# A change to a kernel

A Trainium2 kernel in raw Bass. Each change is traced through the code before it is run; then its result is given, and at the end why.

## The inputs

From the reference program:

~~~python
D_MODEL = 1024
BATCH = 1
SEQ = 128
DEPTH = 1
DEC_BATCH = 1
DEC_SEQ = 512
PAST_LEN = 128
GRID_W = 64
N_HEADS = 8
KV_HEADS = 2
HEAD_DIM = 128
Q_GROUP = N_HEADS // KV_HEADS
ATTN_WIDTH = N_HEADS * HEAD_DIM
KV_WIDTH = KV_HEADS * HEAD_DIM
WINDOW = 128
BLOCK = 128
ROPE_BASE = 10000.0
ROPE_AXIS_FREQS = HEAD_DIM // 4
LRU_WIDTH = 1024
LRU_BLOCKS = 8
LRU_BLOCK_W = LRU_WIDTH // LRU_BLOCKS
LRU_C = 8.0
CONV_W = 4
CONV_PAD_LEFT = 2
PEER_HEADS = 8
N_KEYS = 128
N_EXPERTS = N_KEYS * N_KEYS
PK_DIM = 256
PK_HALF = PK_DIM // 2
PEER_TOPK = 16
PEER_CHUNK = 128
NORM_EPS = 1e-6
NEG_INF = -1e30
IN_COLS = ATTN_WIDTH + 2 * KV_WIDTH + 2 * LRU_WIDTH + 2 * D_MODEL
IN_SPLITS = (ATTN_WIDTH,
             ATTN_WIDTH + KV_WIDTH,
             ATTN_WIDTH + 2 * KV_WIDTH,
             ATTN_WIDTH + 2 * KV_WIDTH + LRU_WIDTH,
             ATTN_WIDTH + 2 * KV_WIDTH + 2 * LRU_WIDTH,
             ATTN_WIDTH + 2 * KV_WIDTH + 2 * LRU_WIDTH + D_MODEL)
~~~

The reference program's inputs, by name, type and shape:

~~~text
x_prompt: float32 [1, 128, 1024]
x_sample: float32 [1, 512, 1024]
c: float32 [1, 1024]
cache_k: float32 [1, 1, 128, 2, 128]
cache_v: float32 [1, 1, 128, 2, 128]
state_h_fwd: float32 [1, 1, 1024]
state_h_bwd: float32 [1, 1, 1024]
c_ctx: float32 [1024]
norm_attn_g: float32 [1, 1024]
norm_ffn_g: float32 [1, 1024]
final_g: float32 [1024]
w_ada: float32 [1, 1024, 6144]
b_ada: float32 [1, 6144]
w_in: float32 [1, 1024, 5632]
attn_sink: float32 [1, 8]
conv_w: float32 [1, 4, 1024]
conv_b: float32 [1, 1024]
lru_w_a: float32 [1, 2, 8, 128, 128]
lru_b_a: float32 [1, 2, 1024]
lru_w_i: float32 [1, 2, 8, 128, 128]
lru_b_i: float32 [1, 2, 1024]
lru_lambda: float32 [1, 2, 1024]
w_attn_o: float32 [1, 1024, 1024]
w_rnn_o: float32 [1, 1024, 1024]
w_out: float32 [1, 1024, 1024]
peer_w_q: float32 [1, 1024, 2048]
peer_keys: float32 [1, 8, 2, 128, 128]
peer_u: float32 [1, 16384, 1024]
peer_v: float32 [1, 16384, 1024]
~~~

## The kernel

This version passes the check below. Parts that the changes do not touch are left out, as marked.

~~~python
from contextlib import ExitStack
import concourse.bass as bass
from concourse import mybir
ALU = mybir.AluOpType
ACT = mybir.ActivationFunctionType
AX_X = mybir.AxisListType.X
F32 = mybir.dt.float32
U32 = mybir.dt.uint32
P = 128
GELU_C = 0.044715
GELU_S = 0.7978845608028654
NEG_BIG = -3.0e38
class Chain:
    def __init__(self, eng, sem):
        self.eng, self.sem, self.n = eng, sem, 0
    def mark(self, ins):
        self.n += 1
        ins.then_inc(self.sem, 1)
        return self.n
    def wait(self, n=None):
        self.eng.wait_ge(self.sem, self.n if n is None else n)
    def link(self, ins):
        self.mark(ins)
        self.wait()
def hybrid_step(nc, ins, outs, ada_scratch):
    y_prompt, y_sample, new_k, new_v, new_hf, new_hb = outs
    D = ins["w_in"].shape[1]
    KD = D // P
    HD = ins["cache_k"].shape[-1]
    NKV = ins["cache_k"].shape[-2]
    NH = ins["attn_sink"].shape[-1]
    G = NH // NKV
    KVW = NKV * HD
    LB = ins["lru_w_a"].shape[2]
    HP = ins["peer_keys"].shape[1] * 2
    PH = HP // 2
    NKEY = ins["peer_keys"].shape[3]
    TOPK = 16
    SLOTS = PH * TOPK
    EPS = 1e-6
    SCALE = float(HD) ** -0.5
    TC = 256
# ... lines 43 to 49 left out
    NT = [n // P for n in TOK]
    CH0 = [0, NT[0]]
    NCH = sum(NT)
    PHASES = (0, 1)
    CTX = TOK[1]
# ... lines 55 to 150 left out
    WR = 4
# ... lines 152 to 155 left out
    tile(("keys",), ("keys", HP // 4 - 1))
# ... lines 157 to 189 left out
    slot = {key: i % WR for i, key in enumerate(tiles)}
    fill = {key: i // WR + 1 for i, key in enumerate(tiles)}
    def tile_source(key):
# ... lines 193 to 196 left out
        else:
            ph, what, i = (*key, 0)[:3]
            w_in = ins["w_in"][0]
            w, c = {
                "xr": (w_in, C_XR + i * P), "xg": (w_in, C_XG + i * P),
                "gr": (w_in, C_GR + i * P), "ga": (w_in, C_GA + i * P),
                "k": (w_in, C_K), "v": (w_in, C_V), "q": (w_in, C_Q + i * P),
                "ro": (ins["w_rnn_o"][0], i * P), "ao": (ins["w_attn_o"][0], i * P),
# ... lines 205 to 235 stand in the diff
        def sb(name, shape, dt=F32):
            return ctx.enter_context(nc.sbuf_tensor(name, shape, dt))
        def sem(name):
# ... lines 239 to 255 stand in the diff
        def wk(i, n=1):
            return work[:, i * N1:(i + n) * N1]
        xc = [wk(0), wk(1)]
        lt, la, le, lth, lti = ([wk(2 + 2 * i), wk(3 + 2 * i)] for i in range(5))
        sm_pair = [wk(4 * i, 4).rearrange("p (h n) -> p h n", h=G) for i in range(2)]
        pT = [wk(8), wk(9)]
        o_sb = [wk(10), wk(11)]
# ... lines 263 to 267 left out
        diag = work[:, 0:DIAGS * P].rearrange("p (i n) -> p i n", i=DIAGS)
        cut = wk(2)[:, 0:P]
        scores_now = [wk(2)[:, (1 + i) * P:(2 + i) * P] for i in range(2)]
        cand = wk(4, 4)
        hot = wk(8, 4)
# ... lines 273 to 275 left out
        x_all = sb("x_all", [P, NCH, D])
        h2_all = sb("h2_all", [P, NCH, D])
        ada_late = {2: h2_all[0:2, C1 + 1:C1 + 3, :], 5: h2_all[0:2, C1:C1 + 1, :]}
        attn = sb("attn", [P, NKV * (N1 + P) + (NT[1] + 1) * KVW + 2 * N1 + 7 * P])
        at_v = NKV * (N1 + P)
        at_cos = at_v + (NT[1] + 1) * KVW
        at_mask = at_cos + 2 * N1
        kT = attn[:, 0:at_v].rearrange("p (h n) -> p h n", h=NKV)
        v_sb = attn[:, at_v:at_cos].rearrange("p (t n) -> p t n", n=KVW)
# ... lines 285 to 291 stand in the diff
        mod_rows = sb("mod_rows", [4 * KD, P])
        mod_b = sb("mod_b", [P, 2, KD])
        mod_a = sb("mod_a", [P, 2, KD])
        gf_row = sb("gf_row", [P, 2, D])
        final_row = sb("final_row", [P, D])
        sink = sb("sink", [P, NH])
        silu_t = sb("silu_t", [P, 2 * KD])
# ... lines 299 to 307 left out
        eidx = sb("eidx", [P, NCH, SLOTS], U32)
        gw = sb("gw", [P, NCH, SLOTS])
        iota16 = sb("iota16", [P, TOPK])
        best = sb("best", [P, 3, SLOTS])
        pos = sb("pos", [P, 3, SLOTS], U32)
        sel = sb("sel", [P, 4, SLOTS])
        it_f = sb("it_f", [P, HP, TOPK])
        sred = sb("sred", [P, 2, PH])
        dots = sb("dots", [P, SLOTS])
        gel = sb("gel", [P, SLOTS])
        ring0_more = sb("ring0_more", [P, 2, D])
# ... lines 319 to 330 stand in the diff
        def ps(key):
            return psum[bank[key]]
        bank_full = [sem(f"bank_full{b}") for b in range(8)]
        bank_free = [sem(f"bank_free{b}") for b in range(8)]
        tile_full = [sem(f"tile_full{s}") for s in range(WR)]
        act_chain, dve_chain = sem("act_chain"), sem("dve_chain")
        act_stage, dve_stage, pe_stage = sem("act_stage"), sem("dve_stage"), sem("pe_stage")
        consts_in, vrows_in, kctx_in, bada_in, x_in, rows_in, final_in, lru_in = map(
            sem, ("consts_in", "vrows_in", "kctx_in", "bada_in", "x_in", "rows_in", "final_in", "lru_in"))
        ada_saved, mod_in = sem("ada_saved"), sem("mod_in")
        vcols_ready, silu_half, silu_ready, ada_ready = map(
            sem, ("vcols_ready", "silu_half", "silu_ready", "ada_ready"))
        lam_abs, lam_exp = sem("lam_abs"), sem("lam_exp")
# ... lines 344 to 349 left out
        neg_ready, prob_ready, o_part, o_ready, attn_ready = map(
            sem, ("neg_ready", "prob_ready", "o_part", "o_ready", "attn_ready"))
        pT_ready = [sem("pT_even_ready"), sem("pT_odd_ready")]
        pq_ready = sem("pq_ready")
        state_ready, state_turned = sem("state_ready"), sem("state_turned")
        soft_ready, route_ready = sem("soft_ready"), sem("route_ready")
        bestdiff = sem("bestdiff")
        row_in = [sem(f"row_in{r}") for r in range(RING)]
        row0_in = [sem(f"row0_in{r}") for r in range(RING0)]
        slot0_used, sums0_done = sem("slot0_used"), sem("sums0_done")
        row_used = {"vector": sem("vector_row_used"), "tensor": sem("tensor_row_used")}
        head_ready, score_ready, topk_done, tiles_left = map(
            sem, ("head_ready", "score_ready", "topk_done", "tiles_left"))
# ... lines 363 to 373 stand in the diff
            return NT[0] + t if ph == 0 else 2 * NT[0] + NT[1] + t
        o_units = [(ph, "o", q) for ph in PHASES for q in quads(ph)]
        ot_units = [(ph, "ot", q) for ph in PHASES for q in quads(ph)]
# ... lines 377 to 382 left out
        def _(sp_):
# ... lines 384 to 402 left out
                dst = keys_tile if key == ("keys",) else w_tile[slot[key]]
                sp_.dma_start(dst, tile_source(key)).then_inc(tile_full[slot[key]], 16)
            load_tile(("keys",))
# ... lines 406 to 436 left out
            for ph in PHASES:
                lo = tiles.index((0, "xr", 0)) + 1 if ph == 0 else tiles.index((1, "xr", 0))
                hi = tiles.index((1, "xr", 0)) if ph == 0 else len(tiles)
                for key in tiles[lo:hi]:
# ... lines 441 to 451 left out
                    if key == (ph, "out", 0):
# ... lines 453 to 455 left out
                        for row, c in ((gate_row, 2), (scale_row, 4), (shift_row, 3)):
                            sp_.dma_start(row, ada_scratch[ph, c * D:(c + 1) * D].partition_broadcast(P)).then_inc(rows_in, 16)
                        sp_.dma_start(ffn_row, ins["norm_ffn_g"][0].partition_broadcast(P)).then_inc(rows_in, 16)
                    load_tile(key)
                    if key == (0, "ga", 0):
                        sp_.wait_ge(v_ready, 2)
                        sp_.dma_start(new_k[0, 0].rearrange("s h d -> s (h d)"), ktok[:, :]).then_inc(saved, 16)
                        sp_.dma_start(new_v[0, 0].rearrange("s h d -> s (h d)"), v_sb[:, 0, :]).then_inc(saved, 16)
                        sp_.wait_ge(saved, 32)
            sp_.wait_ge(sums0_done, 1)
            sp_.dma_start(gf_row[:, 1, :], ada_scratch[1, 5 * D:6 * D].partition_broadcast(P)).then_inc(final_in, 16)
            sp_.dma_start(final_row[:, :], ins["final_g"].partition_broadcast(P)).then_inc(final_in, 16)
# ... lines 468 to 477 stand in the diff
            todo = list(order)
            stage = [0]
            def open_unit(key):
                assert todo.pop(0) == key, key
# ... lines 482 to 484 left out
            def close_unit(key, last):
                last.then_inc(bank_full[bank[key]], 1)
            def arrived(key):
                pe.wait_ge(tile_full[slot[key]], 16 * fill[key])
# ... lines 489 to 501 left out
            close_unit(("vcols",), nc.tensor.transpose(u[:, 0:P], vrows[:, :], ident[:, :]))
            arrived(("keys",))
            for i in range(HP // 4):
                u = open_unit(("keys", i))
                for k in range(4):
                    last = nc.tensor.transpose(u[:, k * P:(k + 1) * P], keys_tile[:, 4 * i + k, :], ident[:, :])
# ... lines 508 to 510 left out
            for kv in range(NKV):
                last = nc.tensor.transpose(u[:, kv * P:(kv + 1) * P], ktok[:, kv * P:(kv + 1) * P], ident[:, :])
# ... lines 513 to 515 left out
            def adaln(n):
                w = arrived(("ada", n))
                u = open_unit(("ada", n))
                for k in range(KD):
                    last = nc.tensor.matmul(u[0:2, 0:TC], cond[:, k, :], w[:, k, :], start=(k == 0), stop=(k == KD - 1))
# ... lines 521 to 527 left out
            for ph in PHASES:
                N = TOK[ph]
                def feature_unit(key, w, col, src, n=N):
                    u = open_unit(key)
                    for k in range(KD):
                        last = nc.tensor.matmul(u[:, 0:n], w[:, k, col:col + P], src[:, k, 0:n],
                                                start=(k == 0), stop=(k == KD - 1))
                    close_unit(key, last)
                def norm1(ph):
                    for t in range(NT[ph]):
                        pe.wait_ge(xn_ready, var1(ph, t) + 1)
                        for i in range(2):
                            u = open_unit((ph, "xt", t, i))
                            for k in range(4):
                                last = nc.tensor.transpose(u[:, k * P:(k + 1) * P],
# ... lines 543 to 620 left out
                def turn_values(i):
                    q = qs[i]
                    Q = NKV * CH0[ph] + i
# ... lines 624 to 630 left out
                for i, q in enumerate(qs):
                    n, kv = q
                    Q = NKV * CH0[ph] + i
# ... lines 634 to 640 left out
                    def values(h):
                        pe.wait_ge(pT_ready[h % 2], G // 2 * Q + h // 2 + 1)
                        for i_, b in enumerate(blocks):
                            last = nc.tensor.matmul(o[:, h * P:(h + 1) * P], pT[h % 2][:, i_ * P:(i_ + 1) * P],
# ... lines 645 to 650 left out
                    for h in range(G):
# ... lines 652 to 654 left out
                        for i_ in range(len(blocks)):
                            last = nc.tensor.transpose(u[:, i_ * P:(i_ + 1) * P],
# ... lines 657 to 672 left out
                def turn_h2(t):
                    pe.wait_ge(xn_ready, var2(ph, t) + 1)
                    for i in range(2):
                        u = open_unit((ph, "h2", t, i))
                        for k in range(4):
                            f = (4 * i + k) * P
                            last = nc.tensor.transpose(u[:, k * P:(k + 1) * P], h2_all[:, CH0[ph] + t, f:f + P], ident[:, :])
                        close_unit((ph, "h2", t, i), last)
                for t in range(NT[ph]):
                    for n in range(D // TC):
# ... lines 683 to 685 left out
                        for k in range(KD):
                            last = nc.tensor.matmul(u[:, 0:TC], mixT[:, k, t * P:(t + 1) * P], w[:, k, :],
# ... lines 688 to 695 left out
                def scores(hp):
                    pe.wait_ge(pq_ready, HP * ph + hp + 1)
                    u = open_unit((ph, "sc", hp))
                    for t in range(NT[ph]):
                        last = nc.tensor.matmul(u[:, t * P:(t + 1) * P], pq_sb[hp % 2][:, t * P:(t + 1) * P],
# ... lines 701 to 709 left out
                scores(HP - 1)
                if ph:
                    pe.drain().then_inc(tiles_left, 1)
                if ph == 0:
                    pe.wait_ge(state_ready, 2 * LB)
# ... lines 715 to 734 stand in the diff
            stage = [0]
            def full(key):
                act.wait_ge(bank_full[bank[key]], use[key])
                return ps(key)
            def end_stage():
                stage[0] += 1
                act.drain().then_inc(act_stage, 1)
                act.wait_ge(pe_stage, stage[0])
                act.wait_ge(dve_stage, stage[0])
            def run(out, in_, func, **kw):
                return nc.scalar.activation(out, in_, func, **kw)
# ... lines 746 to 753 left out
            chain.wait()
            act.drain().then_inc(bank_free[bank[("kctx",)]], 1)
            act.drain().then_inc(bank_free[bank[("vcols",)]], 1)
            end_stage()
            def soft(c):
                act.wait_ge(bestdiff, c + 1)
                run(best[:, 1, :], best[:, 1, :], ACT.Exp).then_inc(soft_ready, 1)
            def gelu_dots(c):
                act.wait_ge(dots_ready, c + 1)
                run(gel[:, :], dots[:, :], ACT.Square).then_inc(gsq_ready, 1)
                act.wait_ge(gcub_ready, c + 1)
# ... lines 765 to 774 stand in the diff
                def norm1(ph):
                    for t in range(NT[ph]):
                        v = var1(ph, t)
                        act.wait_ge(var_ready, v + 1)
                        run(nrm[:, v, 2:3], nrm[:, v, 1:2], ACT.Sqrt).then_inc(std_ready, 1)
                    for t in range(NT[ph]):
                        for i in range(2):
                            u = full((ph, "xt", t, i))
                            for k in range(4):
                                f = 4 * i + k
                                last = run(hT[:, f, t * P:(t + 1) * P], u[:, k * P:(k + 1) * P], ACT.Identity,
                                           scale=mod_a[:, ph, f:f + 1], bias=mod_b[:, ph, f:f + 1])
                            last.then_inc(bank_free[bank[(ph, "xt", t, i)]], 1)
# ... lines 788 to 849 left out
                def exps(i):
                    Q = NKV * CH0[ph] + i
# ... lines 852 to 860 left out
                for i, q in enumerate(qs):
                    n, kv = q
                    Q = NKV * CH0[ph] + i
# ... lines 864 to 902 left out
                for hp in range(HP):
# ... lines 904 to 907 left out
                    chain.link(run(pq_sb[hp % 2][:, 0:N], u[:, 0:N], ACT.Identity))
                    act.drain().then_inc(bank_free[bank[(ph, "pq", hp)]], 1)
                    act.drain().then_inc(pq_ready, 1)
                    if ph and hp:
                        spread(hp - 1)
                if ph:
                    spread(HP - 1)
# ... lines 915 to 946 stand in the diff
            chain = Chain(dve, dve_chain)
            link, mark = chain.link, chain.mark
            stage = [0]
# ... lines 950 to 952 left out
            def free(key):
                dve.drain().then_inc(bank_free[bank[key]], 1)
            def end_stage():
                stage[0] += 1
                dve.drain().then_inc(dve_stage, 1)
# ... lines 958 to 999 left out
            def add_bias(n):
# ... lines 1001 to 1004 left out
                else:
                    at, c = (C1, n - 5 * per_c) if n in ada_topk else (C1 + 1 + (n // per_c - 2), n % per_c)
# ... lines 1007 to 1021 left out
            def serve(n):
                for _ in range(n):
# ... lines 1024 to 1031 left out
                    else:
                        a_, w_ = acc0[s_ % 2], gw[:, 0, s_ - SLOTS:s_ - SLOTS + 1]
                        if s_ < SLOTS + 2:
                            V.tensor_scalar(a_, ring0[r], w_, None, ALU.mult).then_inc(slot0_used, 1)
                        else:
                            dve.wait_ge(slot0_used, RING0 + s_ - 1)
# ... lines 1038 to 1043 stand in the diff
                    if by[turn] != "vector":
                        continue
                    r = slot_of[turn]
                    if table == "u":
                        if c not in x_waited:
# ... lines 1049 to 1063 stand in the diff
                    serve(SLOTS)
                    dve.wait_ge(slot0_used, RING0 + SLOTS)
                    gelu0[0] = True
                dve.drain().then_inc(dots_ready, 1)
                dve.wait_ge(gsq_ready, c + 1)
                V.scalar_tensor_tensor(gel[:, :], gel[:, :], 1.0 / GELU_C, dots[:, :], ALU.add, ALU.mult)\
                    .then_inc(gcub_ready, 1)
                dve.wait_ge(gt_ready, c + 1)
                link(V.scalar_tensor_tensor(gel[:, :], gel[:, :], 1.0, dots[:, :], ALU.add, ALU.mult))
                link(V.scalar_tensor_tensor(gw[:, c, :], gw[:, c, :], 0.5, gel[:, :], ALU.mult, ALU.mult))
            def add_sums(c, acc_):
                x = x_all[:, c, :]
                link(V.tensor_tensor(acc_[0], acc_[0], acc_[1], ALU.add))
                link(V.tensor_tensor(acc_[0], acc_[0], gf_row[:, 0 if c < NT[0] else 1, :], ALU.mult))
                link(V.tensor_tensor(x, x, acc_[0], ALU.add))
            def final(c, scratch):
# ... lines 1080 to 1089 stand in the diff
                shape = [P, TOPK, TOPK]
                link(V.tensor_tensor(s.rearrange("p (i j) -> p i j", i=TOPK), tv[:, 0, :].unsqueeze(2).to_broadcast(shape),
                                     tv[:, 1, :].unsqueeze(1).to_broadcast(shape), ALU.add))
                v0, v1 = (best[:, 0, h * TOPK + 8 * i:h * TOPK + 8 * (i + 1)] for i in range(2))
                p0, p1 = (pos[:, 0, h * TOPK + 8 * i:h * TOPK + 8 * (i + 1)] for i in range(2))
# ... lines 1095 to 1104 left out
            def experts(c, h0, h1):
                nh = h1 - h0
                S = slice(h0 * TOPK, h1 * TOPK)
# ... lines 1108 to 1114 left out
                for s in range(2):
                    at = sel[:, s, S].rearrange("p (h k) -> p h k", h=nh)
# ... lines 1117 to 1120 left out
            def ids(c, h0, h1):
                S = slice(h0 * TOPK, h1 * TOPK)
# ... lines 1123 to 1140 left out
            def route(c, piece):
                if piece < PH:
                    for hp in (2 * piece, 2 * piece + 1):
                        topk(c - C1, hp, late2[:, hp, :] if c == C1 + 1 else late34[:, c - C1 - 2, hp, :])
                    best_sums(c, piece)
                    return
                if piece == PH:
                    best_diffs(c)
                h = 2 * (piece - PH)
                experts(c, h, h + 2)
                ids(c, h, h + 2)
                if piece == PIECES - 1:
                    routed(c)
            dve.wait_ge(x_in, 32)
            for ph in PHASES:
                N = TOK[ph]
# ... lines 1157 to 1264 left out
                def soft(q):
                    n = q[0]
                    kv = q[1]
                    Q = NKV * CH0[ph] + quads(ph).index(q)
                    W = P if ph == 0 else (min(n + 1, NT[ph] - 1) - max(n - 1, 0) + 2) * P
                    for h in range(G):
                        u = full((ph, "s", q, h))
                        sm = sm_pair[Q % 2]
                        if ph == 0:
                            mark(V.tensor_scalar(sm[:, h, 0:W], u[:, 0:W], SCALE, None, ALU.mult))
                        else:
                            m0 = 1 if n == 0 else 0 if n < NT[ph] - 1 else 4
                            mk = mask[:, m0:m0 + W // P, :].rearrange("p i n -> p (i n)")
                            mark(V.scalar_tensor_tensor(sm[:, h, 0:W], u[:, 0:W], SCALE, mk, ALU.mult, ALU.add))
                        free((ph, "s", q, h))
                    chain.wait()
                    link(V.tensor_reduce(q_max[:, Q, :], sm[:, :, 0:W], AX_X, ALU.max))
                    sk = sink[:, kv * G:(kv + 1) * G]
                    link(V.tensor_tensor(q_max[:, Q, :], q_max[:, Q, :], sk, ALU.max))
                    link(V.tensor_tensor(q_dif[:, Q, :], sk, q_max[:, Q, :], ALU.subtract))
                    link(V.tensor_scalar(q_neg[:, Q, :], q_max[:, Q, :], -1.0, None, ALU.mult))
                    dve.drain().then_inc(neg_ready, 1)
                soft(qs[0])
                for i, q in enumerate(qs):
                    Q = NKV * CH0[ph] + i
# ... lines 1290 to 1355 left out
                if ph == 0:
# ... lines 1357 to 1359 left out
                    dve.drain().then_inc(state_turned, 1)
                end_stage()
                if ph == 0:
# ... lines 1363 to 1409 stand in the diff
            def fetch(table, c, k, dst, landed):
                g.indirect_dma_start(dst, None, ins["peer_" + table][0],
                                     bass.IndirectOffsetOnAxis(ap=eidx[:, c, k:k + 1], axis=0)).then_inc(landed, 16)
            pool.wait_ge(head_ready, PH)
            for n in range(2 * SLOTS):
                r = n % RING0
                pool.wait_ge(slot0_used, n + 1)
                fetch("u" if n < SLOTS else "v", 0, n % SLOTS, ring0[r], row0_in[r])
            pool.wait_ge(slot0_used, RING0 + 2 * SLOTS)
            for turn, (table, c, k) in enumerate(turns):
                r, before = slot_of[turn], held_before[turn]
                if table == "u" and k % TOPK == 0:
# ... lines 1422 to 1427 stand in the diff
_INS = ['x_prompt', 'x_sample', 'c', 'cache_k', 'cache_v', 'state_h_fwd', 'state_h_bwd', 'c_ctx', 'norm_attn_g',
        'norm_ffn_g', 'final_g', 'w_ada', 'b_ada', 'w_in', 'attn_sink', 'conv_w', 'conv_b', 'lru_w_a', 'lru_b_a',
        'lru_w_i', 'lru_b_i', 'lru_lambda', 'w_attn_o', 'w_rnn_o', 'w_out', 'peer_w_q', 'peer_keys', 'peer_u',
        'peer_v']
_OUTS = [((1, 128, 1024), 'float32'), ((1, 512, 1024), 'float32'), ((1, 1, 128, 2, 128), 'float32'),
         ((1, 1, 128, 2, 128), 'float32'), ((1, 1, 1024), 'float32'), ((1, 1, 1024), 'float32')]
def _constants(np, tokens, head_dim, block, grid_w, topk):
    freqs = head_dim // 4
    rows = tokens // grid_w
# ... lines 1437 to 1442 left out
    before = np.where(k >= q, 0.0, -1e30).astype(np.float32)
    after = np.where(k <= q, 0.0, -1e30).astype(np.float32)
# ... lines 1445 to 1451 left out
def kernel(**inputs):
# ... lines 1453 to 1457 left out
    arrays, ins, outs = {}, {}, []
    given = {name: _np.ascontiguousarray(inputs[name]) for name in _INS}
    given.update(_constants(_np, 512, 128, 128, 64, 16))
    for name, a in given.items():
        arrays[f"in_{name}_dram"] = a
        ins[name] = nc.dram_tensor(f"in_{name}_dram", a.shape, _mybir.dt.from_np(a.dtype), kind="ExternalInput").ap()
    for i, (shape, dtype) in enumerate(_OUTS):
        dt = _mybir.dt.from_np(_np.dtype(dtype))
        outs.append(nc.dram_tensor(f"out_{i}_dram", shape, dt, kind="ExternalOutput").ap())
    scratch = nc.dram_tensor("ada_scratch", (2, 6144), _mybir.dt.float32, kind="Internal").ap()
# ... lines 1468 to 1470 left out
~~~

## The check

Each version is built for the chip and then run in the instruction-level simulator with its race detector on. The run must end, and the outputs must be finite and agree with the reference within bounds. A version can fail by a data race, a semaphore race, a deadlock, NaN or inf, wrong values, a read of memory that it has not written, or a refusal by the build. The simulator fills memory that was never written with NaN and refuses most reads of bytes that still belong to an earlier tile. The race detector takes semaphore waits and drains, with what follows from them, as order. Queue order serves between TensorE's matmuls and transposes, except in the row-tile case below; on another engine it does not order a compute instruction's write after an earlier compute instruction's read, whatever the distance. It also counts as data races, when nothing orders them, two engines on one PSUM bank and 32-partition quadrant, reads included; two matmuls from different row tiles of one tiling mode into one bank and quadrant; and two Pool instructions in which different Q7 cores both read or both write the same 16 partitions, the cores being counted from each operand's start partition. A wait on an engine's compute instruction covers its earlier compute instructions. Most reads of SBUF or PSUM bytes last written under another tensor's name are refused, padding included.

## Change 1, to the kernel above

~~~diff
--- before.py
+++ after.py
@@ -205,31 +205,54 @@
                 "out": (ins["w_out"][0], i * TC), "pq": (ins["peer_w_q"][0], i * P),
             }[what]
         return w.rearrange("(k p) n -> p k n", p=P)[:, :, c:c + TC]
-    RING = 18
+    RING = 17
     C1 = CH0[1]
-    steps = [[("u", C1)]] + [[("u", c + 1), ("v", c)] for c in range(C1, NCH - 1)] + [[("v", NCH - 1)]]
+    DENSE = (C1, C1 + 1)
+    C3, C4 = C1 + 2, C1 + 3
+    steps = [[("u", C1)], [("u", C1 + 1)], [("u", C3)], [("u", C4), ("v", C3)], [("v", C4)]]
     DIAGS = 4
-    SOFT_AT = 96
     PIECES = PH + 4
     EARLY_SLOTS, EARLY = 6, 36
     EARLY_ROWS = 2
+    BUILD = 4
+    HOTS = 2 * BUILD
+    BUILDS = SLOTS // BUILD
+    STAGE = 16
+    QI = NKEY // 4
+    V_SLOTS, V_FIRST = 5, 3
+    ALONE = 24
     turns = [(*step[n % len(step)], n // len(step)) for step in steps for n in range(len(step) * SLOTS)]
+    step_start = [sum(len(step) for step in steps[:i]) * SLOTS for i in range(len(steps))]
     taken = {"vector": 0, "tensor": 0}
     by, count_after = [], []
     for table, c, k in turns:
-        by.append("tensor" if table == "v" and (c < NCH - 1 or k % 2 == 0) else "vector")
+        by.append("tensor" if table == "v" and c == C4 and k >= ALONE and k % 2 == 0 else "vector")
         taken[by[-1]] += 1
         count_after.append(taken[by[-1]])
-    slot_of = [n % EARLY_SLOTS for n in range(EARLY)]
-    slot_of += [(EARLY_SLOTS + n) % RING for n in range(len(turns) - EARLY)]
-    held_before, fills, landings = [], [0] * RING, []
+    def open_slots(turn):
+        if turn < EARLY:
+            return range(EARLY_SLOTS)
+        if turn < step_start[2]:
+            return range(10)
+        if turn < step_start[3]:
+            return [*range(6), 10]
+        if turn < step_start[4] + ALONE:
+            return [*range(6), *range(10, RING)]
+        return range(RING)
+    slot_of, held_before, fills, landings = [], [], [0] * RING, []
     holder = [None] * RING
-    for n, r in enumerate(slot_of):
+    for n in range(len(turns)):
+        r = min(open_slots(n), key=lambda q: -1 if holder[q] is None else holder[q])
+        slot_of.append(r)
         held_before.append(holder[r])
         holder[r] = n
         fills[r] += 1
         landings.append(16 * fills[r])
     last_by_tensor = {c: k for (table, c, k), b in zip(turns, by) if b == "tensor"}
+    first_by_tensor = ALONE
+    sum_rows = {c: [n for n, (table, c_, k) in enumerate(turns) if table == "v" and c_ == c and by[n] == "vector"]
+                for c in (C3, C4)}
+    finals = [0, C3, *DENSE, C4]
     RING0 = 5
     assert NT[0] == 1
     with ExitStack() as ctx:
@@ -239,17 +262,19 @@
             return ctx.enter_context(nc.semaphore(name))
         N1 = TOK[1]
         TILE = KD * TC
-        big = sb("big", [P, WR * TILE + 2 * KD * N1])
-        w_tile = [big[:, s * TILE:(s + 1) * TILE].rearrange("p (k n) -> p k n", k=KD) for s in range(WR)]
-        keys_tile = big[:, slot[("keys",)] * TILE:(slot[("keys",)] + 1) * TILE].rearrange("p (i d) -> p i d", i=HP)
-        o_h = WR * TILE
+        o_h, o_w = 0, 2 * KD * N1
+        o_keys = o_w + WR * TILE
+        o_mix = o_keys + HP * NKEY
+        big = sb("big", [P, o_mix + KD * N1])
+        w_tile = [big[:, o_w + s * TILE:o_w + (s + 1) * TILE].rearrange("p (k n) -> p k n", k=KD) for s in range(WR)]
+        keys_tile = w_tile[slot[("keys",)]].rearrange("p k n -> p (k n)").rearrange("p (i d) -> p i d", i=HP)
         hT = big[:, o_h:o_h + KD * N1].rearrange("p (k n) -> p k n", k=KD)
         featT = big[:, o_h + KD * N1:o_h + 2 * KD * N1].rearrange("p (k n) -> p k n", k=KD)
-        mix_region = sb("mix_region", [P, KD * N1])
+        mix_region = big[:, o_mix:o_mix + KD * N1]
         mixT = mix_region[:, :].rearrange("p (k n) -> p k n", k=KD)
         lru_w = mix_region[:, :].rearrange("p (w n e) -> p w n e", w=4, n=LB)
-        top_v = mix_region[:, 0:4 * HP * TOPK].rearrange("p (t h k) -> p t h k", t=4, h=HP)
-        top_i = mix_region[:, 4 * HP * TOPK:8 * HP * TOPK].bitcast(U32).rearrange("p (t h k) -> p t h k", t=4, h=HP)
+        top_v = mix_region[:, 2 * D:2 * D + 4 * HP * TOPK].rearrange("p (t h k) -> p t h k", t=4, h=HP)
+        top_i = mix_region[:, 2 * D + 4 * HP * TOPK:2 * D + 8 * HP * TOPK].bitcast(U32).rearrange("p (t h k) -> p t h k", t=4, h=HP)
         acc = [mix_region[:, (2 + i) * D:(3 + i) * D] for i in range(2)]
         assert 8 * HP * TOPK <= 2 * D
         work = sb("work", [P, 12 * N1])
@@ -285,7 +310,7 @@
         cos_sb, sin_sb = attn[:, at_cos:at_cos + N1], attn[:, at_cos + N1:at_mask]
         mask = attn[:, at_mask:at_mask + 7 * P].rearrange("p (i n) -> p i n", n=P)
         ktok = sb("ktok", [P, KVW])
-        keysT = sb("keysT", [P, HP, NKEY])
+        keysT = big[:, o_keys:o_keys + HP * NKEY].rearrange("p (i n) -> p i n", i=HP)
         ident = sb("ident", [P, P])
         vrows = sb("vrows", [P, P])
         vcols = sb("vcols", [P, P])
@@ -319,12 +344,31 @@
         ring0 = [h2_all[:, c, :] for c in range(C1 + 1, NCH)] + [ring0_more[:, i, :] for i in range(2)]
         assert len(ring0) == RING0
         acc0 = [gf_row[:, 1, :], final_row[:, :]]
+        late2 = mix_region[:, 0:2 * D].rearrange("p (h n) -> p h n", h=HP)
+        late34 = big[:, o_h:o_h + KD * N1].rearrange("p (t h n) -> p t h n", t=2, h=HP)
         ring = [attn[:, i * D:(i + 1) * D] for i in range(4)] + [ring0_more[:, i, :] for i in range(2)]
-        ring += [big[:, i * D:(i + 1) * D] for i in range(WR * TILE // D)]
-        ring += [big[:, o_h + KD * N1 + i * D:o_h + KD * N1 + (i + 1) * D] for i in range(KD * N1 // D)]
+        ring += [big[:, o_w + (4 + i) * D:o_w + (5 + i) * D] for i in range(4)]
+        ring += [h2_all[:, C3, :]]
+        ring += [big[:, o_h + (2 + i) * D:o_h + (3 + i) * D] for i in range(2)]
+        ring += [cand[:, i * D:(i + 1) * D] for i in range(2)] + [hot[:, i * D:(i + 1) * D] for i in range(2)]
         assert len(ring) == RING
-        late2 = mix_region[:, 2 * D:4 * D].rearrange("p (h n) -> p h n", h=HP)
-        late34 = big[:, o_h:o_h + KD * N1].rearrange("p (t h n) -> p t h n", t=2, h=HP)
+        o_W = o_h + KD * N1
+        HALF = 2 * QI * P
+        dense_w = {c: big[:, o_W + i * HALF:o_W + (i + 1) * HALF].rearrange("p (q t i) -> p q t i", q=2, i=QI)
+             for i, c in enumerate(DENSE)}
+        assert o_W + 2 * HALF == o_mix + 2 * D
+        sums_sb = {c: big[:, o_W + i * D:o_W + (i + 1) * D] for i, c in enumerate(DENSE)}
+        w_later = nc.dram_tensor("w_later", (len(DENSE), 2, P, QI * P), F32, kind="Internal").ap()
+        out_stage = [h2_all[:, i, :].rearrange("p (q t i) -> p q t i", q=2, i=QI) for i in range(2)]
+        v_tile = [h2_all[:, C1 + 1, :]] + [big[:, o_h + i * D:o_h + (i + 1) * D] for i in range(2)]
+        v_tile += [h2_all[:, i, :] for i in range(2)]
+        assert len(v_tile) == V_SLOTS
+        hot_a = [wk(1 + 2 * (t // BUILD))[:, t % BUILD * P:(t % BUILD + 1) * P] for t in range(HOTS)]
+        hot_b = [gf_row[:, 0, t * P:(t + 1) * P] for t in range(HOTS)]
+        a_rest = attn[:, 4 * D:4 * D + 3 * P]
+        ids_T = {C1: [a_rest[:, i * P:(i + 1) * P] for i in range(3)],
+                 C1 + 1: [ktok[:, 0:P], ktok[:, P:2 * P], vrows[:, :]]}
+        iota128 = vcols
         low = [ctx.enter_context(nc.psum_tensor(f"bank{b}", [P, 512], F32)) for b in range(4)]
         x_psum = [ctx.enter_context(nc.psum_tensor(f"pair{i}", [P, D], F32)) for i in range(2)]
         psum = low + [x_psum[i][:, j * 512:(j + 1) * 512] for i in range(2) for j in range(2)]
@@ -363,11 +407,17 @@
         gw_ready, diag_ready = sem("gw_ready"), sem("diag_ready")
         sums_full, sums_free = sem("sums_full"), sem("sums_free")
         x_ready = sem("x_ready")
+        ids_split, ids_turned, ids_ready = map(sem, ("ids_split", "ids_turned", "ids_ready"))
+        hot_ready, w_full, w_moved, w_saved = map(sem, ("hot_ready", "w_full", "w_moved", "w_saved"))
+        w_back = [sem(f"w_back{q}") for q in range(2)]
+        v_in = [sem(f"v_in{r}") for r in range(V_SLOTS)]
+        v_used = sem("v_used")
         dots_ready, gsq_ready, gcub_ready, gt_ready = map(sem, ("dots_ready", "gsq_ready", "gcub_ready", "gt_ready"))
         fvar_ready, fstd_ready, y_ready = sem("fvar_ready"), sem("fstd_ready"), sem("y_ready")
         saved = sem("saved")
         block = ctx.enter_context(nc.Block())
         V_C, V_G, V_LAM, V_BA, V_BI, V_CW, V_CB, V_SF = 0, 16, 24, 40, 56, 72, 104, 112
+        x_at = {c: x_psum[1 if c == C4 else c % 2] for c in range(C1, NCH)}
         def var1(ph, t):
             return t if ph == 0 else 2 * NT[0] + t
         def var2(ph, t):
@@ -468,10 +518,39 @@
             sp_.wait_ge(state_turned, 1)
             sp_.dma_start(new_hf[0, 0].rearrange("(r x) -> r x", x=P), state_out[0:LB, :]).then_inc(saved, 16)
             sp_.dma_start(new_hb[0, 0].rearrange("(r x) -> r x", x=P), state_out[LB:2 * LB, :]).then_inc(saved, 16)
-            for c in range(NCH):
+            def store(i):
+                c = finals[i]
                 dst = y_prompt[0, c * P:(c + 1) * P, :] if c < NT[0] else y_sample[0, (c - NT[0]) * P:(c - NT[0] + 1) * P, :]
-                sp_.wait_ge(y_ready, c + 1)
+                sp_.wait_ge(y_ready, i + 1)
                 sp_.dma_start(dst, x_all[:, c, :]).then_inc(saved, 16)
+            def save_later(i, g):
+                sp_.wait_ge(w_moved, BUILDS * i + (g + 1) * STAGE // BUILD)
+                sp_.dma_start(w_later[i, :, :, g * STAGE * QI:(g + 1) * STAGE * QI].rearrange("q p x -> p q x"),
+                              out_stage[g % 2].rearrange("p q t i -> p q (t i)")).then_inc(w_saved, 16)
+            def load_v(n):
+                if n >= V_SLOTS:
+                    sp_.wait_ge(v_used, n - V_SLOTS + 1)
+                sp_.dma_start(v_tile[n % V_SLOTS], ins["peer_v"][0, n * P:(n + 1) * P, :]).then_inc(v_in[n % V_SLOTS], 16)
+            store(0)
+            groups = SLOTS // STAGE
+            for g in range(groups):
+                save_later(0, g)
+            sp_.wait_ge(x_ready, 2 * len(DENSE))
+            sp_.wait_ge(head_ready, PH * C4)
+            for n in range(V_FIRST):
+                load_v(n)
+            for g in range(groups):
+                save_later(1, g)
+            sp_.wait_ge(w_saved, 16 * 2 * groups)
+            for n in range(V_FIRST, NKEY):
+                load_v(n)
+                for q in range(2):
+                    if n == (q + 1) * QI + V_SLOTS:
+                        sp_.wait_ge(v_used, (q + 1) * QI)
+                        for i, c in enumerate(DENSE):
+                            sp_.dma_start(dense_w[c][:, q, :, :].rearrange("p t i -> p (t i)"), w_later[i, q]).then_inc(w_back[q], 16)
+            for i in range(1, NCH):
+                store(i)
             sp_.wait_ge(saved, 16 * (4 + NCH))
         @block.tensor
         def _(pe):
@@ -715,20 +794,46 @@
                     u = open_unit(("state",))
                     close_unit(("state",), nc.tensor.transpose(u[0:2 * LB, 0:P], state[:, :], ident[:, :]))
                 end_stage()
+            for i, c in enumerate(DENSE):
+                pe.wait_ge(ids_split, i + 1)
+                for n, src in enumerate((sel[:, 0, :], sel[:, 1, :], gw[:, c, :])):
+                    last = nc.tensor.transpose(psum[0][:, n * P:(n + 1) * P], src, ident[:, :])
+                last.then_inc(ids_turned, 1)
+                for m in range(BUILDS):
+                    b = BUILDS * i + m
+                    pe.wait_ge(hot_ready, b + 1)
+                    if b >= 2:
+                        pe.wait_ge(w_moved, b - 1)
+                    for t in range(BUILD):
+                        at = (b * BUILD + t) % HOTS
+                        last = nc.tensor.matmul(psum[2 + b % 2][:, t * P:(t + 1) * P], hot_b[at], hot_a[at],
+                                                start=True, stop=True)
+                    last.then_inc(w_full, 1)
+            pe.wait_ge(w_moved, len(DENSE) * BUILDS)
+            for n in range(NKEY):
+                q, r = n // QI, n % V_SLOTS
+                if q >= 2 and n % QI == 0:
+                    pe.wait_ge(w_back[q - 2], 16 * len(DENSE))
+                pe.wait_ge(v_in[r], 16 * (n // V_SLOTS + 1))
+                for c in DENSE:
+                    for h in range(2):
+                        last = nc.tensor.matmul(psum[2 * (c % 2) + h][:, :], dense_w[c][:, q % 2, :, n % QI],
+                                                v_tile[r][:, h * 512:(h + 1) * 512], start=(n == 0), stop=(n == NKEY - 1))
+                last.then_inc(v_used, 1)
+            pe.drain().then_inc(sums_full, 1)
+            pe.wait_ge(sums_free, 1)
             for turn, (table, c, k) in enumerate(turns):
                 if by[turn] != "tensor":
                     continue
                 r, n = slot_of[turn], count_after[turn]
-                if k == 0 and c - C1 >= 2:
-                    pe.wait_ge(sums_free, c - C1 - 1)
                 pe.wait_ge(diag_ready, n)
                 pe.wait_ge(row_in[r], landings[turn])
                 for i in range(2):
-                    last = nc.tensor.matmul(psum[2 * (c % 2) + i][:, :], diag[:, (n - 1) % DIAGS, :],
-                                            ring[r][:, i * 512:(i + 1) * 512], start=(k == 0), stop=(k == last_by_tensor[c]))
+                    last = nc.tensor.matmul(psum[i][:, :], diag[:, (n - 1) % DIAGS, :],
+                                            ring[r][:, i * 512:(i + 1) * 512], start=(k == first_by_tensor),
+                                            stop=(k == last_by_tensor[c]))
                 last.then_inc(row_used["tensor"], 1)
-                if k == last_by_tensor[c]:
-                    pe.drain().then_inc(sums_full, 1)
+            pe.drain().then_inc(sums_full, 1)
         @block.scalar
         def _(act):
             chain = Chain(act, act_chain)
@@ -765,10 +870,10 @@
                 run(gel[:, :], gel[:, :], ACT.Tanh, scale=GELU_C * GELU_S).then_inc(gt_ready, 1)
             def spread_x(c):
                 for i in range(2):
-                    run(x_psum[c % 2][:, i * 512:(i + 1) * 512], h2_all[:, c, i * 512:(i + 1) * 512], ACT.Identity)\
+                    run(x_at[c][:, i * 512:(i + 1) * 512], h2_all[:, c, i * 512:(i + 1) * 512], ACT.Identity)\
                         .then_inc(x_ready, 1)
             def final(c):
-                act.wait_ge(fvar_ready, c + 1)
+                act.wait_ge(fvar_ready, finals.index(c) + 1)
                 run(nrm[:, 2 * NCH + c, 2:3], nrm[:, 2 * NCH + c, 1:2], ACT.Sqrt).then_inc(fstd_ready, 1)
             for ph in PHASES:
                 N = TOK[ph]
@@ -915,32 +1020,57 @@
                 end_stage()
                 if ph == 0:
                     soft(0)
-            def diags(c, k0, k1):
-                for turn, (table, c_, k) in enumerate(turns):
-                    if by[turn] != "tensor" or c_ != c or not k0 <= k < k1:
+            def diags():
+                for turn, (table, c, k) in enumerate(turns):
+                    if by[turn] != "tensor":
                         continue
                     n = count_after[turn] - 1
                     if n >= DIAGS:
                         act.wait_ge(row_used["tensor"], n - DIAGS + 1)
                     run(diag[:, n % DIAGS, :], ident[:, :], ACT.Identity, scale=gw[:, c, k:k + 1]).then_inc(diag_ready, 1)
+            def spread_ids(i):
+                act.wait_ge(ids_turned, i + 1)
+                T = ids_T[DENSE[i]]
+                for n in range(3):
+                    last = run(T[n], psum[0][:, n * P:(n + 1) * P], ACT.Identity)
+                last.then_inc(ids_ready, 1)
+            def move_weights(i):
+                for m in range(BUILDS):
+                    b, t0 = BUILDS * i + m, m * BUILD
+                    g = b // (STAGE // BUILD)
+                    act.wait_ge(w_full, b + 1)
+                    if g >= 2 and t0 % STAGE == 0:
+                        act.wait_ge(w_saved, 16 * (g - 1))
+                    built = psum[2 + b % 2][:, :].rearrange("p (t q i) -> p q t i", t=BUILD, i=QI)
+                    run(dense_w[DENSE[i]][:, :, t0:t0 + BUILD, :], built[:, 0:2, :, :], ACT.Identity)
+                    run(out_stage[g % 2][:, :, t0 % STAGE:t0 % STAGE + BUILD, :], built[:, 2:4, :, :], ACT.Identity)\
+                        .then_inc(w_moved, 1)
             soft(C1)
-            for step in steps:
-                v_chunk = [c for table, c in step if table == "v"]
-                u_chunk = [c for table, c in step if table == "u"]
-                for c in v_chunk:
-                    act.wait_ge(gw_ready, c - C1 + 1)
-                    diags(c, 0, SOFT_AT)
-                if u_chunk and u_chunk[0] + 1 < NCH:
-                    spread_x(u_chunk[0] + 1)
-                    soft(u_chunk[0] + 1)
-                for c in v_chunk:
-                    diags(c, SOFT_AT, SLOTS)
-                for c in u_chunk:
-                    gelu_dots(c)
-                if step is steps[0]:
-                    final(0)
-                for c in v_chunk:
-                    final(c)
+            spread_x(C1 + 1)
+            soft(C1 + 1)
+            gelu_dots(C1)
+            final(0)
+            spread_x(C3)
+            spread_ids(0)
+            move_weights(0)
+            soft(C3)
+            gelu_dots(C1 + 1)
+            spread_ids(1)
+            move_weights(1)
+            soft(C4)
+            gelu_dots(C3)
+            spread_x(C4)
+            gelu_dots(C4)
+            act.wait_ge(sums_full, 1)
+            for c in DENSE:
+                for h in range(2):
+                    last = run(sums_sb[c][:, h * 512:(h + 1) * 512], psum[2 * (c % 2) + h][:, :], ACT.Identity)
+            last.then_inc(sums_free, 1)
+            for c in finals[1:-1]:
+                final(c)
+            act.wait_ge(gw_ready, C4 - C1 + 1)
+            diags()
+            final(C4)
         @block.vector
         def _(dve):
             V = nc.vector
@@ -1038,6 +1168,7 @@
                             V.scalar_tensor_tensor(a_, ring0[r], w_, a_, ALU.mult, ALU.add).then_inc(slot0_used, 1)
                     served[0] += 1
             next_turn, x_waited = [0], []
+            row_sums = {C3: acc, C4: [x_psum[i][:, :] for i in range(2)]}
             def rows(n):
                 for turn in range(next_turn[0], next_turn[0] + n):
                     table, c, k = turns[turn]
@@ -1049,15 +1180,19 @@
                             x_waited.append(c)
                             dve.wait_ge(x_ready, 2 * (c - C1 + 1))
                         dve.wait_ge(row_in[r], landings[turn])
-                        V.tensor_tensor_reduce(ring[r], ring[r], x_psum[c % 2][:, :], 1.0, 0.0, ALU.mult, ALU.add,
+                        V.tensor_tensor_reduce(ring[r], ring[r], x_at[c][:, :], 1.0, 0.0, ALU.mult, ALU.add,
                                                dots[:, k:k + 1]).then_inc(row_used["vector"], 1)
                     else:
-                        a_ = acc[k // 2 % 2]
-                        if k >= 4:
-                            dve.wait_ge(row_used["vector"], count_after[turn - 4])
+                        i = sum_rows[c].index(turn)
+                        a_ = row_sums[c][i % 2]
+                        if i >= 2:
+                            dve.wait_ge(row_used["vector"], count_after[sum_rows[c][i - 2]])
                         dve.wait_ge(row_in[r], landings[turn])
-                        V.scalar_tensor_tensor(a_, ring[r], gw[:, c, k:k + 1], a_, ALU.mult, ALU.add)\
-                            .then_inc(row_used["vector"], 1)
+                        if i < 2:
+                            V.tensor_scalar(a_, ring[r], gw[:, c, k:k + 1], None, ALU.mult).then_inc(row_used["vector"], 1)
+                        else:
+                            V.scalar_tensor_tensor(a_, ring[r], gw[:, c, k:k + 1], a_, ALU.mult, ALU.add)\
+                                .then_inc(row_used["vector"], 1)
                 next_turn[0] += n
             def gelu_dots(c):
                 if c == 0:
@@ -1080,10 +1215,10 @@
                 x, v = x_all[:, c, :], 2 * NCH + c
                 variance(v, x, scratch)
                 dve.drain().then_inc(fvar_ready, 1)
-                dve.wait_ge(fstd_ready, c + 1)
+                dve.wait_ge(fstd_ready, finals.index(c) + 1)
                 r = inverse_root(v)
                 V.scalar_tensor_tensor(x, x, r, final_row[:, :], ALU.mult, ALU.mult).then_inc(y_ready, 1)
-                dve.wait_ge(y_ready, c + 1)
+                dve.wait_ge(y_ready, finals.index(c) + 1)
             def best_sums(c, h):
                 s = cand[:, h * TOPK * TOPK:(h + 1) * TOPK * TOPK]
                 tv = top_v[:, max(c - C1, 0), 2 * h:2 * h + 2, :]
@@ -1363,47 +1498,86 @@
                     routed(0)
                     dve.drain().then_inc(slot0_used, RING0)
                     served[0] = 0
+            def split_ids(c):
+                if c == C1:
+                    link(V.scalar_tensor_tensor(iota128[:, :].rearrange("p (a b) -> p a b", b=TOPK),
+                                                iota16[:, 0:P // TOPK].unsqueeze(2).to_broadcast([P, P // TOPK, TOPK]),
+                                                float(TOPK), iota16[:, :].unsqueeze(1).to_broadcast([P, P // TOPK, TOPK]),
+                                                ALU.mult, ALU.add))
+                link(V.tensor_scalar(pos[:, 1, :], eidx[:, c, :], 7, None, ALU.logical_shift_right))
+                link(V.tensor_scalar(pos[:, 2, :], eidx[:, c, :], NKEY - 1, None, ALU.bitwise_and))
+                link(V.tensor_copy(sel[:, 0:2, :], pos[:, 1:3, :]))
+                dve.drain().then_inc(ids_split, 1)
+            def one_hots(i, m):
+                b = BUILDS * i + m
+                hi, lo, weight = ids_T[DENSE[i]]
+                if m == 0:
+                    dve.wait_ge(ids_ready, i + 1)
+                if b >= 2:
+                    dve.wait_ge(w_full, b - 1)
+                for t in range(m * BUILD, (m + 1) * BUILD):
+                    V.tensor_scalar(hot_a[t % HOTS], iota128[:, :], hi[:, t:t + 1], weight[:, t:t + 1], ALU.is_equal, ALU.mult)
+                    last = V.tensor_scalar(hot_b[t % HOTS], iota128[:, :], lo[:, t:t + 1], None, ALU.is_equal)
+                last.then_inc(hot_ready, 1)
             def add_peer(c):
-                dve.wait_ge(sums_full, c - C1 + 1)
-                halves = [slice(i * 512, (i + 1) * 512) for i in range(2)]
-                if c == NCH - 1:
-                    dve.wait_ge(row_used["vector"], count_after[-1])
-                    for i, h in enumerate(halves):
-                        link(V.tensor_tensor(acc[0][:, h], psum[2 * (c % 2) + i][:, :], acc[0][:, h], ALU.add))
-                    add_sums(c, acc)
-                else:
-                    for i, h in enumerate(halves):
-                        mark(V.tensor_tensor(acc[0][:, h], psum[2 * (c % 2) + i][:, :], gf_row[:, 1, h], ALU.mult))
-                    chain.wait()
-                    dve.drain().then_inc(sums_free, 1)
-                    link(V.tensor_tensor(x_all[:, c, :], x_all[:, c, :], acc[0], ALU.add))
+                dve.wait_ge(sums_full, 2)
+                link(V.tensor_copy(acc[0], x_psum[0][:, :]))
+                link(V.tensor_tensor(acc[1], x_psum[1][:, :], acc[0], ALU.add))
+                for i, h in enumerate([slice(i * 512, (i + 1) * 512) for i in range(2)]):
+                    link(V.tensor_tensor(acc[0][:, h], psum[i][:, :], acc[1][:, h], ALU.add))
+                x = x_all[:, c, :]
+                link(V.tensor_tensor(acc[0], acc[0], gf_row[:, 1, :], ALU.mult))
+                link(V.tensor_tensor(x, x, acc[0], ALU.add))
+            def add_dense(c):
+                link(V.tensor_tensor(sums_sb[c], sums_sb[c], gf_row[:, 1, :], ALU.mult))
+                link(V.tensor_tensor(x_all[:, c, :], x_all[:, c, :], sums_sb[c], ALU.add))
+            def share(total, i, n):
+                return total * (i + 1) // n - total * i // n
+            def step_end(c):
+                dve.wait_ge(row_used["vector"], count_after[max(n for n in range(next_turn[0]) if turns[n][:2] == ("u", c))])
+                gelu_dots(c)
+                dve.drain().then_inc(gw_ready, 1)
             routed(C1)
-            first = 0
-            for step in steps:
-                n_turns = len(step) * SLOTS
-                if step is steps[-1]:
-                    for a_ in acc:
-                        link(V.memset(a_, 0.0))
-                left = n_turns - (next_turn[0] - first)
-                if step[0][0] == "u" and step[0][1] + 1 < NCH:
-                    for piece in range(PIECES):
-                        route(step[0][1] + 1, piece)
-                        rows(left * (piece + 1) // PIECES - left * piece // PIECES)
-                else:
-                    rows(left)
-                first += n_turns
-                for table, c in step:
-                    if table == "u":
-                        dve.wait_ge(row_used["vector"], count_after[first - len(step)])
-                        gelu_dots(c)
-                        dve.drain().then_inc(gw_ready, 1)
-                if step is steps[0]:
-                    dve.wait_ge(final_in, 48)
-                    final(0, hot[:, 0:D])
-                for table, c in step:
-                    if table == "v":
-                        add_peer(c)
-                        final(c, acc[1])
+            left = SLOTS - next_turn[0]
+            for piece in range(PIECES):
+                route(C1 + 1, piece)
+                rows(share(left, piece, PIECES))
+            step_end(C1)
+            dve.wait_ge(final_in, 48)
+            final(0, hot[:, 0:D])
+            split_ids(C1)
+            for piece in range(PIECES):
+                route(C3, piece)
+                n_rows, n_hots = share(SLOTS, piece, PIECES), share(BUILDS, piece, PH) if piece < PH else 0
+                for m in range(n_hots):
+                    one_hots(0, BUILDS * piece // PH + m)
+                    rows(share(n_rows, m, n_hots))
+                if not n_hots:
+                    rows(n_rows)
+            step_end(C1 + 1)
+            split_ids(C1 + 1)
+            for m in range(BUILDS):
+                one_hots(1, m)
+                rows(m % 2)
+            left = SLOTS - BUILDS // 2
+            for piece in range(PIECES):
+                route(C4, piece)
+                rows(share(left, piece, PIECES))
+            step_end(C3)
+            rows(2 * SLOTS)
+            step_end(C4)
+            rows(ALONE)
+            dve.wait_ge(row_used["vector"], count_after[step_start[4] - 1])
+            add_sums(C3, acc)
+            final(C3, acc[1])
+            dve.wait_ge(sums_free, 1)
+            for c in DENSE:
+                add_dense(c)
+                final(c, acc[1])
+            rows(SLOTS - ALONE)
+            dve.wait_ge(row_used["vector"], count_after[sum_rows[C4][-1]])
+            add_peer(C4)
+            final(C4, acc[1])
         @block.gpsimd
         def _(pool):
             g = nc.gpsimd
@@ -1422,6 +1596,12 @@
                     pool.wait_ge(head_ready, PH * c + k // TOPK + 1)
                 if turn == EARLY:
                     pool.wait_ge(tiles_left, 1)
+                if turn == step_start[2]:
+                    pool.wait_ge(x_ready, 2 * (C3 - C1 + 1))
+                if turn == step_start[3]:
+                    pool.wait_ge(head_ready, PH * NCH)
+                if turn == step_start[4] + ALONE:
+                    pool.wait_ge(sums_full, 1)
                 if before is not None:
                     pool.wait_ge(row_used[by[before]], count_after[before])
                 fetch(table, c, k, ring[r], row_in[r])
~~~

### Trace

1. Hunks in order.
   - Ring plan: RING 17, five steps, `open_slots`, DENSE = chunks 1 and 2, C3 = 3, C4 = 4.
   - `big` absorbs `keysT` and `mix_region`; `top_v`/`top_i` move to mix 2D..4D and `late2` to 0..2D.
   - New views: `dense_w`, `sums_sb`, `out_stage`, `v_tile`, `hot_a`, `hot_b`, `ids_T`, `iota128`, and DRAM `w_later`.
   - New semaphores: `ids_*`, `hot_ready`, `w_full`, `w_moved`, `w_saved`, `w_back`, `v_in`, `v_used`; `x_at` for banks 4..7.
   - SP: `store`, `save_later`, `load_v`.
   - PE: id transposes, 64 builds, 128 dense rounds, then gathered rows into banks 0 and 1.
   - ACT: `spread_ids`, `move_weights`, a new sequence.
   - DVE: `split_ids`, `one_hots`, `add_dense`, a new schedule.
   - Pool: three new waits.

2. Space. Before: `big` 8192+8192, `mix_region` 4096, `keysT` 2048, 22528 words in all. After: `o_w` 8192, `o_keys` 16384, `o_mix` 18432, end 22528. SBUF does not grow.

3. Layout of `dense_w`. `o_W` = 4096 and HALF = 2*32*128 = 8192, so chunk 1 holds 4096..12288 and chunk 2 holds 12288..20480; `o_mix + 2*D` = 20480 satisfies the assert. Ring slots 6..9 lie at 12288..16384. Can chunk 2 weights land on live rows? Slots 6..9 stop at `step_start[2]`, and `move_weights(1)` follows `gelu_dots(C1 + 1)`, whose `dots_ready` comes after those rows. `late2` (18432..20480) is consumed by `route(C1 + 1, ...)` earlier still.

4. Ring slots 10..16. Slot 10 is `h2_all[:, C3]`; Pool waits `x_ready` 2*(3-1+1) = 6, the spread of C3. Slots 11 and 12 cover the C4 scores, with 13..16 in `cand` and `hot`; Pool waits `head_ready` 40, when all five chunks have ids. The body of `routed` is not printed, so its scratch use stays unseen. Ring length is 4+2+4+1+2+4 = 17.

5. `acc` shares bytes with `top_v`/`top_i`. The first C3 row sum is in step 3, after all `route(C4, ...)` pieces and `step_end(C3)`, whose links wait on DVE. Its first two writes are `tensor_scalar`, so no memset is needed.

6. `x_at`: C1 pair 1, C2 pair 0, C3 pair 1, C4 pair 1. `spread_x(C3)` follows ACT `gelu_dots(C1)`, and `spread_x(C4)` follows `gelu_dots(C3)`. The old readers are behind `dots_ready` each time. C4 row sums use both pairs only after `step_end(C4)`.

7. Id turning. DVE writes `sel[:, 0:2]` by a linked copy, drains into `ids_split`; PE transposes three [128,128] blocks into bank 0 (384 columns); ACT copies them and increments `ids_ready`. Could DVE overwrite `sel` early? Experts pieces come at piece 8 or later, while `one_hots(0, 0)` waits for `ids_ready` 1 in piece 0. Closed for the printed writers.

8. Build arithmetic. BUILDS = 32, HOTS = 8. For token t, `hot_a[slot, hi]` carries the weight and `hot_b[slot, lo]` is 1, so the matmul gives out[lo, hi]. The view `p (t q i) -> p q t i` gives hi = 32q+i. The dense round for n takes `dense_w[c][:, q % 2, :, n % QI]` against peer_v rows n*128+lo, matching id>>7 and id&127. Values agree.

9. Build banks. Build b uses bank 2+b%2. b = 2: PE waits `w_moved` 1, so build 0 has been read. b = 63 waits 62. DVE at b waits `w_full` b-1, which frees the one-hot set of build b-2. Each bank's four matmuls all have `start=True, stop=True` on disjoint columns; clearing bits leaves data intact.

10. `out_stage`. Group g = b//4 uses `out_stage[g % 2]`. SP in `save_later(0, g)`: `sp_.wait_ge(w_moved, BUILDS * i + (g + 1) * STAGE // BUILD)`, then a DMA with `.then_inc(w_saved, 16)`. Waits are `w_moved` 4 for save 0, 8 for save 1. ACT at g = 2: `act.wait_ge(w_saved, 16 * (g - 1))`, value 16, meant as "save 0 has finished reading h2_all[0]".
    Can save 1 be in flight at that point? It needs only `w_moved` 8, which ACT's own moves of builds 4..7 provide just before the wait. SP issues save 1 without waiting on save 0. The same semaphore then receives sixteen increments from each of two outstanding DMAs.

11. Does the common SP queue order them? The Trainium skill's DMA page says completion is not FIFO per issuing engine, and that two in-flight DMAs sharing one semaphore can pass an intermediate threshold with increments from the later one. So 16 may be made of both saves' increments while part of `h2_all[:, 0, :]` is still being read. ACT then overwrites it at build 8. No other line orders that write: `w_full` and `hot_ready` come from PE and DVE, which do not wait for the saves.
    A middle trip, g = 5: value 64, with saves 0..4 possibly issued, the same ambiguity. Last, g = 15: value 224, with saves 0..14 issued. Every trip has it.

12. Contrast of the other DMA semaphores. `v_in` is one per tile, and a tile is refilled only after `v_used`, so one load per semaphore is outstanding. `row_in` is one per slot with `held_before`. `w_back[q]` is waited at 32, its full total. SP's `w_saved` wait at 16*2*8 = 256 is a total. Only the ACT wait is intermediate with two in flight.

13. SP reload. `w_back` loads for q at n = 37 and n = 69 wait `v_used` 32 and 64, so PE has left that half. PE waits `w_back[0]` at n = 64 and `w_back[1]` at 96. `w_later` is read after the 256 total. Ordered.

14. Progress. DVE places all 32 first-chunk one-hot sets in pieces 0..7, before `best_diffs(C3)`, so ACT finishes `move_weights(0)` before `soft(C3)` is needed. SP's `head_ready` 32 arrives with the C3 route, before `save_later(1, ...)`. Pool's `sums_full` 1 lies behind dense rounds that do not need Pool. No cycle shows.

15. Finish. `sums_sb` (4096..6144) overwrites dense weights only after `sums_full` 1, a drain behind all dense matmuls. `add_peer` reads one PSUM operand per instruction, as does `scalar_tensor_tensor` into `x_psum`. PE's later writes to banks 0 and 1 wait for `sums_free`. `finals` = [0, 3, 1, 2, 4] matches both engines and the stores.

16. Weighing. Space, operands, values and progress hold on the printed lines. The fault met first is the `w_saved` wait at group 2 of the first dense chunk: increments of save 0 or save 1 can meet it. The overwrite of `out_stage` is the data side of the same fault. The forecast is a semaphore race reported there.

Verdict before the run: it fails with a semaphore race (chance of passing: 10 in 100).

### Result

The version failed with a semaphore race.

~~~text
SemaphoreRace: Activation (I-6196) waits for semaphore $209 w_saved >= 16, which can be met by SP (I-336) (incremented it to 16) and also by SP (I-338) (incremented it to 32): on hardware the wait may pass after either.
~~~

## Trying a fix

Steps 10 and 11 found it: the Activation's `w_saved >= 16` is the group 2 wait, and SP's I-336 and I-338 are saves 0 and 1, counting to 16 and 32. Each `out_stage` buffer needs its own semaphore, which keeps both saves free to overlap; SP's total must then cover both.

~~~diff
--- before.py
+++ after.py
@@ -409,5 +409,6 @@
         x_ready = sem("x_ready")
         ids_split, ids_turned, ids_ready = map(sem, ("ids_split", "ids_turned", "ids_ready"))
-        hot_ready, w_full, w_moved, w_saved = map(sem, ("hot_ready", "w_full", "w_moved", "w_saved"))
+        hot_ready, w_full, w_moved = map(sem, ("hot_ready", "w_full", "w_moved"))
+        w_saved = [sem(f"w_saved{s}") for s in range(2)]
         w_back = [sem(f"w_back{q}") for q in range(2)]
         v_in = [sem(f"v_in{r}") for r in range(V_SLOTS)]
@@ -527,5 +528,5 @@
                 sp_.wait_ge(w_moved, BUILDS * i + (g + 1) * STAGE // BUILD)
                 sp_.dma_start(w_later[i, :, :, g * STAGE * QI:(g + 1) * STAGE * QI].rearrange("q p x -> p q x"),
-                              out_stage[g % 2].rearrange("p q t i -> p q (t i)")).then_inc(w_saved, 16)
+                              out_stage[g % 2].rearrange("p q t i -> p q (t i)")).then_inc(w_saved[g % 2], 16)
             def load_v(n):
                 if n >= V_SLOTS:
@@ -542,5 +543,6 @@
             for g in range(groups):
                 save_later(1, g)
-            sp_.wait_ge(w_saved, 16 * 2 * groups)
+            for s in range(2):
+                sp_.wait_ge(w_saved[s], 16 * groups)
             for n in range(V_FIRST, NKEY):
                 load_v(n)
@@ -1041,5 +1043,5 @@
                     act.wait_ge(w_full, b + 1)
                     if g >= 2 and t0 % STAGE == 0:
-                        act.wait_ge(w_saved, 16 * (g - 1))
+                        act.wait_ge(w_saved[g % 2], 16 * (g // 2))
                     built = psum[2 + b % 2][:, :].rearrange("p (t q i) -> p q t i", t=BUILD, i=QI)
                     run(dense_w[DENSE[i]][:, :, t0:t0 + BUILD, :], built[:, 0:2, :, :], ACT.Identity)
~~~

Save g + 2 needs `w_moved` counts that follow the ACT wait for save g, so one save per semaphore is outstanding. With `groups` = 8, parity carries over to the second chunk; the last ACT wait is 16 * 7 = 112, and each semaphore ends at 128, which SP awaits. One semaphore more is used. The remaining risk is a second fault in the dense rounds or in left-out routing lines, since only this wait was reported; the printed order elsewhere holds. Chance of passing: 73 in 100.

The patched version passed the check.

The run confirms that one semaphore per staging buffer, with both awaited before the reload, removes the fault, and that no second one stood behind it in the simulator; the patched version was not run on a chip. It cures the fault and gives up only one more semaphore: save 1 may still be in flight beside save 0. No other printed wait needs the same mending.

## Why change 1 failed

The deciding rule is on the Trainium skill's DMA page: each DMA engine posts its own increment and completion is not FIFO per issuing engine, so DMAs in flight together need separate semaphores where a wait must show that one of them has finished while another may be uncounted. Before the change the one printed wait on `saved` below its final total, `sp_.wait_ge(saved, 32)`, counted both stores issued by then, and the later stores are issued after it.

A chip can be harmed: ACT may overwrite `out_stage[0]` while save 0 still reads it, putting wrong weights in `w_later`.

The trace in hindsight. Steps 10 and 11 decided it, on the same wait and threshold as the message. Their counts for g = 2, 5 and 15 agree with the code, as does the closing total in step 12.

Step 12's contrast with `v_in` and `w_back` holds, and those lines are unchanged in the patched version. Its pass clears, for the simulator, the doubts closed in steps 3 to 9 and 13 to 15. Step 4 left the body of `routed` open as not printed, and step 7 was limited to printed writers; the verdict rested on neither. The overwrite in step 16 is the data side of the same fault, absent once the semaphores are split.

To carry over. When a change double-buffers DMA stores out of staging tiles, find which of those DMAs can be in flight when a wait below the semaphore's total is reached. If one that the wait does not count can already be in flight on the same semaphore, issued without waiting on the older ones, the wait does not show that the older ones have finished reading their tiles. A wait that counts every DMA issued so far, with the next issued only after it, is safe.
